# A change to a kernel

A Trainium2 kernel in raw Bass. Each change is traced through the code before it is run; then its result is given, and at the end why.

## The inputs

From the reference program:

~~~python
D_MODEL = 2048
BATCH = 1
SEQ = 256
DEPTH = 1
MEM_LEN = 256
HEAD_DIM = 128
D_MIX = D_MODEL
N_MOBA_HEADS = D_MIX // 2 // HEAD_DIM
MOBA_WIDTH = N_MOBA_HEADS * HEAD_DIM
N_MEM_HEADS = 4
MEM_WIDTH = N_MEM_HEADS * HEAD_DIM
POOL_WIDTH = D_MIX - MOBA_WIDTH - MEM_WIDTH
POOL_WINDOWS = (2, 4, 8, 16)
N_POOL_GROUPS = len(POOL_WINDOWS)
POOL_GROUP_DIM = POOL_WIDTH // N_POOL_GROUPS
MOBA_BLOCK = 256
MOBA_TOPK = 3
QUERY_CHUNK = 32
EPS = 1e-6
IN_SIZES = (MOBA_WIDTH, MOBA_WIDTH, MOBA_WIDTH, MOBA_WIDTH,
            POOL_WIDTH, POOL_WIDTH,
            MEM_WIDTH, MEM_WIDTH)
D_IN = sum(IN_SIZES)
IN_OFFSETS = [int(o) for o in np.cumsum(IN_SIZES)[:-1]]
kernel_name = "hybrid_moba_pool_memory_layer"
_drawn_inputs = setup_inputs
def setup_inputs(seed: int = 0) -> dict:
    key = jax.random.key(seed)
    ks = jax.random.split(key, 11)
    f32 = jnp.float32
    x = jax.random.normal(ks[0], (BATCH, SEQ, D_MODEL), f32)
    mem = jax.random.normal(ks[1], (BATCH, MEM_LEN, D_MODEL), f32)
    norm_g = 1.0 + 0.02 * jax.random.normal(ks[2], (DEPTH, D_MODEL), f32)
    mem_norm_g = 1.0 + 0.02 * jax.random.normal(ks[3], (DEPTH, D_MODEL), f32)
    w_in = jax.random.normal(ks[4], (DEPTH, D_MODEL, D_IN), f32) * D_MODEL ** -0.5
    w_mem_kv = jax.random.normal(ks[5], (DEPTH, D_MODEL, 2 * MEM_WIDTH), f32) * D_MODEL ** -0.5
    w_pool = jax.random.normal(ks[6], (DEPTH, N_POOL_GROUPS, POOL_GROUP_DIM, POOL_GROUP_DIM), f32) * POOL_GROUP_DIM ** -0.5
    pool_scale = 1.0 + 0.1 * jax.random.normal(ks[7], (DEPTH, POOL_WIDTH), f32)
    w_out = jax.random.normal(ks[8], (DEPTH, D_MIX, D_MODEL), f32) * D_MIX ** -0.5
    final_norm_g = 1.0 + 0.02 * jax.random.normal(ks[9], (D_MODEL,), f32)
    return {"x": x, "mem": mem, "norm_g": norm_g, "mem_norm_g": mem_norm_g,
            "w_in": w_in, "w_mem_kv": w_mem_kv, "w_pool": w_pool,
            "pool_scale": pool_scale, "w_out": w_out, "final_norm_g": final_norm_g}
def setup_inputs(seed=0):
    import zlib
    import numpy as np
    out = dict(_drawn_inputs(seed))
    spreads = {}
    factors = {'norm_g': 7.001, 'mem_norm_g': 8.0, 'final_norm_g': 2.789}
    for name, (base, spread) in spreads.items():
        noise = np.random.default_rng([zlib.crc32(name.encode()), seed]).standard_normal(out[name].shape)
        drawn = base * np.exp(spread * noise) if base else spread * noise
        out[name] = __import__('jax').numpy.asarray(drawn.astype(out[name].dtype))
    for name, factor in factors.items():
        out[name] = (out[name] * factor).astype(out[name].dtype)
    return out
~~~

## The kernel

This version passes the check below. Parts that the changes do not touch are left out, as marked.

~~~python
from contextlib import ExitStack
import concourse.bass as bass
from concourse import mybir
F32 = mybir.dt.float32
F32R = mybir.dt.float32r
ALU = mybir.AluOpType
ACT = mybir.ActivationFunctionType
AX = mybir.AxisListType
P = 128
D = 2048
S = 256
M = 256
HD = 128
KT = D // P
COLS = 512
NF = COLS // P
TH = S // P
EPS = 1e-6
SCALE = HD ** -0.5
WINDOWS = (2, 4, 8, 16)
PAD = WINDOWS[-1] // 2
MASKED = -3.0e35
TPP = 2
PPG = KT // TPP
MC = TPP * P
RAW = 8
HALVED = 3
MEM_CHUNKS = (1, 2, 4, 8, 12)
SPLIT = 4
(MK, MV, Q0, Q1, K0, K1, V0, V1, GA0, GA1, U, GP, QM, GM, OUT0) = range(15)
GROUPS = OUT0 + D // COLS
LAST = GROUPS - 1
PIECES = GROUPS * PPG
TOKENS_ON_ROWS = (MV, V0, V1)
CAUSAL_JOBS = {V1: 0, GA0: 1}
MEM_JOB = GM
JOBS = (V1, GA0, GM)
FACTOR = {Q0: SCALE, Q1: SCALE, QM: SCALE, GA0: 0.5, GA1: 0.5, GP: 0.5, GM: 0.5}
BRANCHES = (V1, GA0, GP, GM)
SQUARE_STEPS = {16: (0,), 17: (1,), 18: (2,), 19: (3,), 24: (4,), 25: (5,), 26: (6,), 27: (7,)}
X_FIRST = PPG + 2
X_GAIN, POOL_SCALE = 0, KT
X_MEAN, X_SPREAD = 20, 22
GATES = (GA0, GA1, GP, GM)
def build(nc, x, mem, x_t, mem_head, columns, w_in, w_mem_kv, w_pool, w_out, final_g, out):
    with ExitStack() as ctx:
        def sb(name, shape, dt=F32, stack=ctx):
            return stack.enter_context(nc.sbuf_tensor(name, shape, dt))
        def sem(name):
            return ctx.enter_context(nc.semaphore(name))
        w_raw = sb("w_raw", [P, RAW, TPP, COLS])
        w_hi = sb("w_hi", [P, SPLIT, TPP, COLS], F32R)
        w_lo = sb("w_lo", [P, SPLIT, TPP, COLS], F32R)
        early = ExitStack()
        xT = sb("xT", [P, KT, 2, S], F32R, early)
        early.close()
        w_end = sb("w_end", [P, SPLIT, 2, TPP, COLS], F32R)
        early = ExitStack()
        mem_raw = sb("mem_raw", [P, KT + KT * S], F32, early)
        x_t_raw = sb("x_t_raw", [P, KT, S], F32, early)
        early.close()
        yT = sb("yT", [P, KT, 2, S], F32R)
        sb("past_yT", [P, KT])
        early = ExitStack()
        memT = sb("memT", [P, KT, 2, S], F32R, early)
        early.close()
        early = ExitStack()
        qT = sb("qT", [P, 2 * NF, S], F32, early)
        kT = sb("kT", [P, 2 * NF, S], F32, early)
        early.close()
        x_res = sb("x_res", [P, TH, D])
        early = ExitStack()
        qmT = sb("qmT", [P, NF, S], F32, early)
        early.close()
        v = sb("v", [P, TH, 2 * COLS])
        fg = sb("fg", [P, D])
        mkT = sb("mkT", [P, NF, S])
        mv = sb("mv", [P, TH, COLS])
        early = ExitStack()
        rows = sb("rows", [P, TH, D], F32, early)
# ... lines 81 to 91 left out
        squares = sb("squares", [P, D // 2], F32, early)
        end_scaled = sb("end_scaled", [P, TH, COLS], F32, early)
        early.close()
        probs_end = sb("probs_end", [P, 2 * NF, 2 * S])
        att = sb("att", [P, 2, NF, S])
        part_b = sb("part_b", [P, NF, S])
        gate = sb("gate", [P, NF, S])
        ident = sb("ident", [P, P])
        mask = sb("mask", [P, P])
        ones = sb("ones", [P, P])
        diag = sb("diag", [P, TH, P])
        x_rstd = sb("x_rstd", [P, 1, S])
        mem_rstd = sb("mem_rstd", [P, 1, M])
        cols = sb("cols", [P, KT + NF])
        wp = sb("wp", [P, NF, P])
        inv_cnt = sb("inv_cnt", [P, NF, WINDOWS[-1]])
        nmax = sb("nmax", [P, NF, 2])
        sums = sb("sums", [P, NF, 2])
        rsum = sb("rsum", [P, NF, 2])
        ssq_in = sb("ssq_in", [P, 2, TH, 2])
        ms_in = sb("ms_in", [P, 2, TH])
        rstd_in = sb("rstd_in", [P, 2, TH])
        ssq = sb("ssq", [P, TH, D // COLS])
        sst = sb("sst", [P, TH])
        ms = sb("ms", [P, TH])
        rstd = sb("rstd", [P, TH])
        power = sb("power", [P, 2])
        ps = ctx.enter_context(nc.psum_tensor("ps", [P, 8, 512], F32))
        landed = [sem(f"landed{i}") for i in range(RAW)]
        first_landed = [sem(f"first_landed{i}") for i in range(HALVED)]
        cols_landed = sem("cols_landed")
        mem_first_landed = sem("mem_first_landed")
        wp_landed = sem("wp_landed")
        mem_landed = [sem(f"mem_landed{i}") for i in range(len(MEM_CHUNKS))]
        x_landed = [sem(f"x_landed{i}") for i in range(PPG)]
        rows_landed = [sem(f"rows_landed{i}") for i in range(2 * TH)]
        fg_landed = sem("fg_landed")
        res_landed = sem("res_landed")
        hi_done = sem("hi_done")
        lo_done = sem("lo_done")
        piece_used = sem("piece_used")
# ... lines 133 to 168 left out
        summed = sem("summed")
        sq_done = sem("sq_done")
        weighted = sem("weighted")
        half_used = sem("half_used")
        ms2_ready = sem("ms2_ready")
        rstd2_ready = sem("rstd2_ready")
        end_weighted = sem("end_weighted")
        finished_dve = sem("finished_dve")
        finished_act = sem("finished_act")
        stored = sem("stored")
        dve_self = sem("dve_self")
        end = slice(D - COLS, D)
# ... lines 181 to 183 left out
        out_dram = out[0].rearrange("(h p) d -> h p d", p=P)
        def mem_columns(i):
            return slice(KT + MEM_CHUNKS[i] * S, KT + (*MEM_CHUNKS, KT)[i + 1] * S)
        def mem_t(kt):
            return mem_raw[:, KT + kt * S:KT + (kt + 1) * S]
        def bank0(g):
            return 4 * (g % 2)
        def halves_of(n):
            if LAST * PPG <= n < LAST * PPG + SPLIT:
                return w_end[:, n % SPLIT, 0], w_end[:, n % SPLIT, 1]
            return w_hi[:, n % SPLIT], w_lo[:, n % SPLIT]
        def pieces_to_split(n):
            ahead = n - (LAST * PPG - SPLIT)
            if ahead < 0:
                return range(n + SPLIT, n + SPLIT + 1)
            return range(min(n + SPLIT + ahead, PIECES), min(n + SPLIT + ahead + 2, PIECES))
        block = ctx.enter_context(nc.Block())
        @block.sync
        def _(sp):
            def mem_slices(i):
                sp.dma_start(mem_raw[:, mem_columns(i)], mem_head[:, mem_columns(i)]).then_inc(mem_landed[i], 16)
            def first_half(a):
                sp.dma_start(w_raw[:, a, 0], kv_dram[0, a, :, 0]).then_inc(first_landed[a], 16)
            def second_half(a):
                sp.dma_start(w_raw[:, a, 1], kv_dram[0, a, :, 1]).then_inc(landed[a], 16)
            sp.dma_start(mem_raw[:, 0:KT + S], mem_head[:, 0:KT + S]).then_inc(mem_first_landed, 16)
            second_half(0)
            mem_slices(1)
            first_half(1)
            second_half(1)
            mem_slices(2)
            first_half(2)
            second_half(2)
            for a in range(HALVED, PPG):
                if TPP * a in MEM_CHUNKS:
                    mem_slices(MEM_CHUNKS.index(TPP * a))
                sp.dma_start(w_raw[:, a], kv_dram[0, a]).then_inc(landed[a], 16)
            sp.dma_start(cols[:, :], columns).then_inc(cols_landed, 16)
            for a in range(PPG):
                sp.wait_ge(lo_done, a + 1)
                sp.dma_start(w_raw[:, a], kv_dram[1, a]).then_inc(landed[a], 16)
                sp.dma_start(x_t_raw[:, TPP * a:TPP * (a + 1)], x_t[:, TPP * a:TPP * (a + 1)]
                             ).then_inc(x_landed[a], 16)
            sp.dma_start(wp[:, :, :], w_pool).then_inc(wp_landed, 16)
            with sp.Fori(0, OUT0 - Q0) as g:
                for a in range(PPG):
                    sp.wait_ge(lo_done, g * PPG + (PPG + a + 1))
                    sp.dma_start(w_raw[:, a], in_dram[bass.ds(g, 1), a].rearrange("g p t c -> p (g t) c")
                                 ).then_inc(landed[a], 16)
            with sp.Fori(0, GROUPS - OUT0) as g:
                for a in range(PPG):
                    sp.wait_ge(lo_done, g * PPG + ((OUT0 - 1) * PPG + a + 1))
                    sp.dma_start(w_raw[:, a], out_w_dram[bass.ds(g, 1), a].rearrange("g p t c -> p (g t) c")
                                 ).then_inc(landed[a], 16)
            for h in range(TH):
                for i in range(3):
                    c = slice(i * COLS, (i + 1) * COLS)
                    sp.wait_ge(finished_dve, 3 * h + i + 1)
                    sp.dma_start(out_dram[h, :, c], x_res[:, h, c]).then_inc(stored, 16)
                sp.wait_ge(finished_act, h + 1)
                sp.dma_start(out_dram[h, :, D - COLS:], end_scaled[:, h]).then_inc(stored, 16)
            sp.wait_ge(stored, 16 * 4 * TH)
        @block.gpsimd
        def _(pool):
            pool.memset(ones[:, :], 1.0).then_inc(ones_ready, 1)
            pool.memset(ident[:, :], 0.0).then_inc(pool_self, 1)
            pool.memset(mask[:, :], 0.0).then_inc(pool_self, 1)
            pool.memset(power[:, :], -0.5).then_inc(consts_ready, 1)
            pool.wait_ge(pool_self, 2)
            pool.affine_select(out=ident[:, :], in_=ident[:, :], compare_op=ALU.not_equal, fill=1.0, base=0,
                               pattern=[[-1, P]], channel_multiplier=1).then_inc(consts_ready, 1)
            pool.affine_select(out=mask[:, :], in_=mask[:, :], compare_op=ALU.is_ge, fill=MASKED, base=0,
                               pattern=[[-1, P]], channel_multiplier=1).then_inc(consts_ready, 1)
            for t in range(WINDOWS[-1]):
                pool.memset(inv_cnt[:, :, t:t + 1], 1.0 / (t + 1)).then_inc(pool_self, 1)
            pool.wait_ge(pool_self, 2 + WINDOWS[-1])
            for i, w in enumerate(WINDOWS):
                pool.memset(inv_cnt[:, i, w - 1:], 1.0 / w).then_inc(consts_ready, 1)
            for i in range(2):
                pool.wait_ge(ms_ready, i + 1)
                pool.tensor_tensor(rstd_in[:, i], ms_in[:, i], power[:, :], ALU.pow).then_inc(rstd_ready, 1)
            pool.wait_ge(evacuated, MK + 1)
            pool.wait_ge(spread_read, 2)
            pool.tensor_tensor(mkT[:, :, :], mkT[:, :, :], mem_rstd[:, :, :].to_broadcast([P, NF, M]),
                               ALU.mult).then_inc(mk_scaled, 1)
            pool.wait_ge(pv_done, 4)
            for buf in (u_pad, sum_a, sum_b):
                pool.memset(buf[:, :, 0:PAD], 0.0).then_inc(pads_zero, 1)
            for i, g in enumerate(GATES):
                pool.wait_ge(gate_tanh, i + 1)
                pool.wait_ge(att_ready, 2 * (i + 1))
                pool.tensor_tensor(gate[:, :, :], gate[:, :, :], att[:, i % 2], ALU.mult).then_inc(gate_att, 1)
            pool.wait_ge(fg_landed, 16)
            for g in range(OUT0, LAST):
                c = (g - OUT0) * COLS
                pool.wait_ge(sq_done, TH * (g - OUT0 + 1))
                for h in range(TH):
                    pool.tensor_tensor(x_res[:, h, c:c + COLS], x_res[:, h, c:c + COLS], fg[:, c:c + COLS],
                                       ALU.mult).then_inc(weighted, 1)
            for h in range(TH):
                pool.wait_ge(ms2_ready, h + 1)
                pool.tensor_tensor(rstd[:, h:h + 1], ms[:, h:h + 1], power[:, 0:1], ALU.pow).then_inc(rstd2_ready, 1)
        @block.tensor
        def _(pe):
            def spread_rstd(bank):
                for h in range(TH):
                    m = pe.matmul(ps[:, bank, h * P:(h + 1) * P], ones[:, :], diag[:, h], start=True, stop=True)
                m.then_inc(spread, 1)
            def rows_are_features(n, moving):
                hi, lo = halves_of(n)
                g, a = divmod(n, PPG)
                for t in range(TPP):
                    kt = a * TPP + t
                    if n < HALVED and t == 1:
                        pe.wait_ge(mem_lo, kt + 1)
                        pe.wait_ge(lo_done, n + 1)
                    for pair in ((0, 1), (2, 3)):
                        for f in pair:
                            pe.matmul(ps[:, bank0(g) + f, :], hi[:, t, f * P:(f + 1) * P], moving[:, kt],
                                      start=(kt == 0), stop=(kt == KT - 1), skip_group_check=True)
                        for f in pair if kt else ():
                            m = pe.matmul(ps[:, bank0(g) + f, 0:S], lo[:, t, f * P:(f + 1) * P], moving[:, kt, 0],
                                          start=False, stop=(kt == KT - 1), skip_group_check=True)
                    if n == 0 and t == 0:
                        pe.wait_ge(first_lo, 1)
                    if kt == 0:
                        for f in range(NF):
                            pe.matmul(ps[:, bank0(g) + f, 0:S], lo[:, t, f * P:(f + 1) * P], moving[:, kt, 0],
                                      start=False, stop=False, skip_group_check=True)
                m.then_inc(piece_used, 1)
            def rows_are_tokens(n, stationary, halves=range(TH)):
                hi, lo = halves_of(n)
                g, a = divmod(n, PPG)
                for t in range(TPP):
                    kt = a * TPP + t
                    for h in halves:
                        acc = ps[:, bank0(g) + h, :]
                        tok = slice(h * P, (h + 1) * P)
                        pe.matmul(acc, stationary[:, kt, 0, tok], hi[:, t, :], start=(kt == 0), stop=False)
                        pe.matmul(acc, stationary[:, kt, 0, tok], lo[:, t, :], start=False, stop=False)
                        m = pe.matmul(acc, stationary[:, kt, 1, tok], hi[:, t, :], start=False, stop=(kt == KT - 1))
                return m
            def scores(g, pair):
                for f in range(2 * pair, 2 * pair + 2):
                    b = bank0(g + 1) + f
                    if g == MEM_JOB:
                        pe.wait_ge(mk_scaled, 1)
                        for h in range(TH):
                            m = pe.matmul(ps[:, b, h * M:(h + 1) * M], qmT[:, f, h * P:(h + 1) * P], mkT[:, f, :],
                                          start=True, stop=True)
                    else:
                        head = NF * CAUSAL_JOBS[g] + f
                        pe.matmul(ps[:, b, 0:P], qT[:, head, 0:P], kT[:, head, 0:P], start=True, stop=True)
                        m = pe.matmul(ps[:, b, P:P + S], qT[:, head, P:S], kT[:, head, :], start=True, stop=True)
                m.then_inc(scores_ready, 1)
            def turn_probs(g, pair):
                pe.wait_ge(probs_ready, 2 * JOBS.index(g) + pair + 1)
                for f in range(2 * pair, 2 * pair + 2):
                    b = bank0(g + 1) + f
                    if g == MEM_JOB:
                        for h in range(TH):
                            for k in range(TH):
                                m = pe.transpose(ps[:, b, k * S + h * P:k * S + (h + 1) * P],
                                                 probs_end[:, f, h * M + k * P:h * M + (k + 1) * P], ident[:, :])
                    else:
                        for c in range(3):
                            m = pe.transpose(ps[:, b, c * P:(c + 1) * P], probs[:, f, c * P:(c + 1) * P], ident[:, :])
                m.then_inc(probs_turned, 1)
            def weigh_values(g, pair):
# ... lines 353 to 355 left out
                for f in range(2 * pair, 2 * pair + 2):
                    b = bank0(g + 1) + f
                    if g == MEM_JOB:
                        for k in range(TH):
                            m = pe.matmul(ps[:, b, 0:S], mv[:, k, f * HD:(f + 1) * HD],
                                          probs_end[:, NF + f, k * S:(k + 1) * S], start=(k == 0), stop=(k == 1))
                    else:
                        c = (NF * CAUSAL_JOBS[g] + f) * HD
                        pe.matmul(ps[:, b, 0:S], v[:, 0, c:c + HD], probsT[:, f, 0:S], start=True, stop=False)
                        m = pe.matmul(ps[:, b, P:S], v[:, 1, c:c + HD], probsT[:, f, S:S + P],
                                      start=False, stop=True)
                m.then_inc(pv_done, 1)
            def keep_warm(count, bank):
                for i in range(count):
                    pe.matmul(ps[:, bank, 0:P], ones[:, :], ones[:, :], start=True, stop=True)
            pe.wait_ge(ones_ready, 1)
            keep_warm(10, 7)
            for n in range(PIECES):
                g, a = divmod(n, PPG)
                if a == 0 and 2 <= g < OUT0 + 2:
                    pe.wait_ge(evacuated, g - 1)
                if a == 0 and g >= OUT0 + 2:
                    pe.wait_ge(summed, g - 1 - OUT0)
                if a == 0 and g - 1 in BRANCHES:
                    pe.wait_ge(att_ready, 2 * (BRANCHES.index(g - 1) + 1))
                if a == 0 and g == Q1:
                    pe.wait_ge(spread_read, 1)
                if g == MK:
                    pe.wait_ge(mem_lo, TPP * (a + 1) if a >= HALVED else TPP * a + 1)
                if g == Q0:
                    pe.wait_ge(x_lo, a + 1)
                if a == 0 and g == V1:
                    pe.wait_ge(spread_read, 2)
                if g >= OUT0 and a % 2 == 0:
                    pe.wait_ge(y_lo, min(a // 2 + 1, len(GATES)))
                if n == 0:
                    pe.wait_ge(first_hi, 1)
                elif n < HALVED:
                    pe.wait_ge(first_lo, n + 1)
                else:
                    pe.wait_ge(lo_done, n + 1)
                if g == LAST:
                    m = rows_are_tokens(n, yT, range(0, 1))
                    if a == PPG - 1:
                        m.then_inc(half_used, 1)
                elif g >= OUT0:
                    rows_are_tokens(n, yT).then_inc(piece_used, 1)
                elif g in TOKENS_ON_ROWS:
                    rows_are_tokens(n, memT if g == MV else xT).then_inc(piece_used, 1)
                else:
                    rows_are_features(n, memT if g == MK else xT)
                if n == X_SPREAD:
                    pe.wait_ge(diag_ready, 1)
                    spread_rstd(7)
                if g == V0 and a == 2:
                    pe.wait_ge(diag_ready, 2)
                    spread_rstd(3)
                if g in JOBS:
                    if a == 0:
                        pe.wait_ge(evacuated, g)
                        scores(g, 0)
                        scores(g, 1)
                    if a == 4:
                        turn_probs(g, 0)
                    if a == 5:
                        turn_probs(g, 1)
                        weigh_values(g, 0)
                    if a == 6:
                        weigh_values(g, 1)
                if g == GP and a == 5:
                    pe.wait_ge(wp_landed, 16)
                    pe.wait_ge(pooled_ready, NF)
                    for i in range(NF):
                        m = pe.matmul(ps[:, bank0(g + 1) + i, 0:S], wp[:, i, :], u_pad[:, i, PAD:], start=True, stop=True)
                    m.then_inc(mixed, 1)
            for a in range(PPG):
                m = rows_are_tokens(LAST * PPG + a, yT, range(1, 2))
            m.then_inc(half_used, 1)
        @block.scalar
        def _(act):
            def split_hi(n):
                if SPLIT <= n < LAST * PPG:
                    act.wait_ge(piece_used, n - SPLIT + 1)
                elif n == LAST * PPG:
                    act.wait_ge(piece_used, OUT0 * PPG)
                elif n >= LAST * PPG + SPLIT:
                    act.wait_ge(piece_used, n - 2 * SPLIT + 1)
                act.wait_ge(landed[n % RAW], 16 * (n // RAW + 1))
                act.activation(halves_of(n)[0], w_raw[:, n % RAW], ACT.Copy).then_inc(hi_done, 1)
            def split_first_hi(n, t):
                if t == 0:
                    act.wait_ge(first_landed[n], 16)
                    act.activation(w_hi[:, n, 0], w_raw[:, n, 0], ACT.Copy).then_inc(first_hi, 1)
                else:
                    act.wait_ge(landed[n], 16)
                    act.activation(w_hi[:, n, 1], w_raw[:, n, 1], ACT.Copy).then_inc(hi_done, 1)
            def square_rows(k):
                i, h, c = k // 4, k // 2 % 2, k % 2
                act.wait_ge(rows_landed[k // 2], 16)
                part = rows[:, h, c * D // 2:(c + 1) * D // 2]
                act.activation(part, part, ACT.Square, accum_out=ssq_in[:, i, h, c:c + 1]).then_inc(squared, 1)
            def mem_to_hi(kts):
                for kt in kts:
                    if kt == 0:
                        act.wait_ge(mem_first_landed, 16)
                    elif kt in MEM_CHUNKS:
                        act.wait_ge(mem_landed[MEM_CHUNKS.index(kt)], 16)
                    act.activation(memT[:, kt, 0], mem_t(kt), ACT.Copy,
                                   scale=mem_raw[:, kt:kt + 1]).then_inc(mem_hi, 1)
            def x_to_hi(b):
                act.wait_ge(x_landed[b], 16)
                for kt in (2 * b, 2 * b + 1):
                    m = act.activation(xT[:, kt, 0], x_t_raw[:, kt], ACT.Copy,
                                       scale=cols[:, X_GAIN + kt:X_GAIN + kt + 1])
                m.then_inc(x_hi, 1)
            def exps(g, pair):
# ... lines 472 to 475 left out
                for f in range(2 * pair, 2 * pair + 2):
                    for h in range(TH):
                        c, w = (h * M, M) if g == MEM_JOB else (h * P, P + h * P)
                        dst = probs_end if g == MEM_JOB else probs
                        m = act.activation(dst[:, f, c:c + w], ps[:, bank0(g + 1) + f, c:c + w], ACT.Exp,
                                           scale=rstd_in[:, 0, h:h + 1],
                                           bias=nmax[:, f, h:h + 1], accum_out=sums[:, f, h:h + 1])
                m.then_inc(exp_done, 1)
            def copy_probsT(g, pair):
                j = 2 * JOBS.index(g) + pair
                act.wait_ge(probs_turned, j + 1)
                w = 2 * S if g == MEM_JOB else S + P
                b = bank0(g + 1) + 2 * pair
                dst = probs_end[:, NF + 2 * pair:NF + 2 * pair + 2] if g == MEM_JOB else probsT[:, 2 * pair:2 * pair + 2]
                act.activation(dst[:, :, 0:w], ps[:, b:b + 2, 0:w], ACT.Copy).then_inc(probsT_ready, 1)
            def copy_att(g, pair):
                j = JOBS.index(g)
                act.wait_ge(pv_done, 2 * j + pair + 1)
                if g == MEM_JOB:
                    act.wait_ge(y_ready, 2)
                b = bank0(g + 1) + 2 * pair
                act.activation(att[:, min(j, 1), 2 * pair:2 * pair + 2], ps[:, b:b + 2, 0:S],
                               ACT.Copy).then_inc(att_ready, 1)
            def square_sum(h, c, i):
                if sq_count[0]:
                    act.wait_ge(sq_done, sq_count[0])
                act.activation(squares[:, 0:c.stop - c.start], x_res[:, h, c], ACT.Square, scale=D ** -0.5,
                               accum_out=ssq[:, h, i:i + 1]).then_inc(sq_done, 1)
                sq_count[0] += 1
            sq_count = [0]
# ... lines 506 to 513 left out
            for n in range(PIECES):
# ... lines 515 to 542 left out
                if g in JOBS:
# ... lines 544 to 551 left out
                    if a == 6:
                        copy_att(g, 1)
                if g == GA1 and a == 2:
                    act.wait_ge(scores_ready, 4)
                    for h in range(TH):
                        act.dma_start(x_res[:, h], x_dram[h]).then_inc(res_landed, 16)
                    act.dma_start(fg[:, :], final_g.rearrange("(a d) -> a d", a=1).partition_broadcast(P)
                                  ).then_inc(fg_landed, 16)
                if g == GP and a == 5:
                    act.wait_ge(mixed, 1)
                    act.wait_ge(y_ready, 1)
                    for i in range(NF):
                        m = act.activation(att[:, 0, i], ps[:, bank0(g + 1) + i, 0:S], ACT.Copy,
                                           scale=cols[:, POOL_SCALE + i:POOL_SCALE + i + 1])
                        if i % 2:
                            m.then_inc(att_ready, 1)
                if g in GATES and a == PPG - 1:
                    act.wait_ge(evacuated, g + 1)
                    act.activation(part_b[:, :, :], gate[:, :, :], ACT.Tanh).then_inc(gate_tanh, 1)
                if g - 1 in GATES:
                    i = GATES.index(g - 1)
                    if a == 1:
                        act.wait_ge(y_ready, i + 1)
                        act.activation(yT[:, NF * i:NF * (i + 1), 0], gate[:, :, :], ACT.Copy).then_inc(y_hi, 1)
                if OUT0 <= g < LAST and a == PPG - 1:
                    c = (g - OUT0) * COLS
                    act.wait_ge(summed, g - OUT0 + 1)
                    for h in range(TH):
                        square_sum(h, slice(c, c + COLS), g - OUT0)
            for h in range(TH):
                act.wait_ge(summed, LAST - OUT0 + h + 1)
                square_sum(h, end, LAST - OUT0)
                act.wait_ge(end_weighted, h + 1)
                act.wait_ge(rstd2_ready, h + 1)
                act.activation(end_scaled[:, h], end_scaled[:, h], ACT.Copy, scale=rstd[:, h:h + 1]).then_inc(finished_act, 1)
        @block.vector
        def _(dve):
            steps = [0]
            def settle(ins):
                steps[0] += 1
                ins.then_inc(dve_self, 1)
                dve.wait_ge(dve_self, steps[0])
            def split_lo(n):
                hi, lo = halves_of(n)
                dve.wait_ge(hi_done, n + 1)
                dve.tensor_tensor(lo, w_raw[:, n % RAW], hi.bitcast(F32), ALU.subtract).then_inc(lo_done, 1)
            def mean_square(i):
                dve.wait_ge(squared, 4 * i + 4)
                settle(dve.tensor_reduce(ms_in[:, i], ssq_in[:, i], AX.X, ALU.add))
                dve.tensor_scalar(ms_in[:, i], ms_in[:, i], 1.0 / D, EPS, ALU.mult, ALU.add).then_inc(ms_ready, 1)
            def split_first_lo(n, t):
                if t == 0:
                    dve.wait_ge(first_hi, n + 1)
                    dve.tensor_tensor(w_lo[:, n, 0], w_raw[:, n, 0], w_hi[:, n, 0].bitcast(F32), ALU.subtract
                                      ).then_inc(first_lo, 1)
                else:
                    dve.wait_ge(hi_done, n + 1)
                    dve.tensor_tensor(w_lo[:, n, 1], w_raw[:, n, 1], w_hi[:, n, 1].bitcast(F32), ALU.subtract
                                      ).then_inc(lo_done, 1)
            def mem_to_lo(kts):
                for kt in kts:
                    dve.wait_ge(mem_hi, kt + 1)
                    dve.scalar_tensor_tensor(out=memT[:, kt, 1], in0=mem_t(kt),
                                             scalar=mem_raw[:, kt:kt + 1],
                                             in1=memT[:, kt, 0].bitcast(F32),
                                             op0=ALU.mult, op1=ALU.subtract).then_inc(mem_lo, 1)
            def x_to_lo(b):
                dve.wait_ge(x_hi, b + 1)
                for kt in (2 * b, 2 * b + 1):
                    m = dve.scalar_tensor_tensor(out=xT[:, kt, 1], in0=x_t_raw[:, kt],
                                                 scalar=cols[:, X_GAIN + kt:X_GAIN + kt + 1],
                                                 in1=xT[:, kt, 0].bitcast(F32), op0=ALU.mult, op1=ALU.subtract)
                m.then_inc(x_lo, 1)
            def spread_diag(i):
                dve.wait_ge(rstd_ready, i + 1)
                for h in range(TH):
                    m = dve.tensor_scalar(diag[:, h], ident[:, :], rstd_in[:, i, h:h + 1], None, ALU.mult)
                m.then_inc(diag_ready, 1)
            def evacuate(g):
                if g == MV:
                    dve.tensor_copy(mv[:, :, :], ps[:, bank0(g):bank0(g) + TH, :]).then_inc(evacuated, 1)
                    return
                if g in TOKENS_ON_ROWS:
                    dst = {V0: v[:, :, 0:COLS], V1: v[:, :, COLS:]}[g]
                    for h in range(TH):
                        m = dve.tensor_scalar(dst[:, h], ps[:, bank0(g) + h, :], rstd_in[:, 0, h:h + 1], None, ALU.mult)
                    m.then_inc(evacuated, 1)
                    return
                dst = {MK: mkT, QM: qmT, Q0: qT[:, 0:NF], Q1: qT[:, NF:], K0: kT[:, 0:NF], K1: kT[:, NF:],
                       U: u_pad[:, :, PAD:]}.get(g, gate)
# ... lines 642 to 651 left out
            def scale_max(own):
                dve.tensor_tensor(nmax[:, own, :], nmax[:, own, :], rstd_in[:, 0:1, :].to_broadcast([P, 2, TH]),
                                  ALU.mult).then_inc(max_ready, 1)
            def mask_and_max(g, pair):
                j = 2 * JOBS.index(g) + pair
# ... lines 657 to 670 left out
            def normalise(g, pair):
                j = 2 * JOBS.index(g) + pair
                dve.wait_ge(exp_done, j + 1)
                own = slice(2 * pair, 2 * pair + 2)
                settle(dve.reciprocal(rsum[:, own, :], sums[:, own, :]))
                for h in range(TH):
                    c, w = (h * M, M) if g == MEM_JOB else (h * P, P + h * P)
                    part = (probs_end if g == MEM_JOB else probs)[:, own, c:c + w]
                    m = dve.tensor_tensor(part, part, rsum[:, own, h:h + 1].to_broadcast([P, 2, w]), ALU.mult)
                m.then_inc(probs_ready, 1)
# ... lines 681 to 705 left out
            for n in range(PIECES):
# ... lines 707 to 729 left out
                if n == 31:
                    dve.wait_ge(spread, 1)
                    spread_diag(1)
                if g == V0 and a == 4:
                    dve.wait_ge(spread, 2)
                    dve.tensor_copy(mem_rstd[:, 0, :], ps[:, 3, 0:M]).then_inc(spread_read, 1)
                    for h in range(TH):
                        m = dve.tensor_scalar(mv[:, h], mv[:, h], rstd_in[:, 1, h:h + 1], None, ALU.mult)
                    m.then_inc(mv_scaled, 1)
                if g in JOBS:
# ... lines 740 to 744 left out
                    if a == 2:
                        normalise(g, 1)
                if g == GP and a == 0:
                    pool_windows()
                if g - 1 in GATES:
                    i = GATES.index(g - 1)
                    if a == 1:
                        dve.wait_ge(gate_att, i + 1)
                        dve.scalar_tensor_tensor(out=gate[:, :, :], in0=part_b[:, :, :], scalar=1.0, in1=gate[:, :, :],
                                                 op0=ALU.add, op1=ALU.mult).then_inc(y_ready, 1)
                    if a == 2:
                        dve.wait_ge(y_hi, i + 1)
                        own = slice(NF * i, NF * (i + 1))
                        dve.tensor_tensor(yT[:, own, 1], gate[:, :, :], yT[:, own, 0].bitcast(F32),
                                          ALU.subtract).then_inc(y_lo, 1)
                if OUT0 <= g < LAST and a == PPG - 1:
                    dve.wait_ge(piece_used, n + 1)
                    if g == OUT0:
                        dve.wait_ge(res_landed, 16 * TH)
                    c = (g - OUT0) * COLS
                    dve.tensor_tensor(x_res[:, :, c:c + COLS], ps[:, bank0(g):bank0(g) + TH, :],
                                      x_res[:, :, c:c + COLS], ALU.add).then_inc(summed, 1)
            dve.wait_ge(sq_done, TH * (LAST - OUT0))
            settle(dve.tensor_reduce(sst[:, :], ssq[:, :, 0:LAST - OUT0], AX.X, ALU.add))
            settle(dve.tensor_scalar(sst[:, :], sst[:, :], EPS, None, ALU.add))
            for h in range(TH):
                dve.wait_ge(half_used, h + 1)
                dve.tensor_tensor(x_res[:, h, end], ps[:, bank0(LAST) + h, :], x_res[:, h, end], ALU.add).then_inc(summed, 1)
                dve.wait_ge(summed, LAST - OUT0 + h + 1)
                dve.wait_ge(fg_landed, 16)
                dve.tensor_tensor(end_scaled[:, h], x_res[:, h, end], fg[:, end], ALU.mult).then_inc(end_weighted, 1)
                dve.wait_ge(sq_done, TH * (LAST - OUT0) + h + 1)
                dve.tensor_tensor(ms[:, h:h + 1], sst[:, h:h + 1], ssq[:, h, LAST - OUT0:], ALU.add).then_inc(ms2_ready, 1)
                dve.wait_ge(rstd2_ready, h + 1)
                dve.wait_ge(weighted, TH * (LAST - OUT0))
                for c in range(0, D - COLS, COLS):
                    dve.tensor_scalar(x_res[:, h, c:c + COLS], x_res[:, h, c:c + COLS], rstd[:, h:h + 1], None,
                                      ALU.mult).then_inc(finished_dve, 1)
def kernel(**inputs):
    import numpy as _np
    import concourse.bacc as _bacc
    from concourse import mybir as _mybir
    from concourse.bass_utils import run_bass_kernel_spmd as _run
    def turned(a):
        return a[0].T.reshape(KT, P, S).transpose(1, 0, 2)
    def pieces(w):
        return w[0].reshape(PPG, TPP, P, -1, COLS).transpose(3, 0, 2, 1, 4)
    def column(a):
        return a[0].reshape(-1, P).T
    laid_out = {
        "x": inputs["x"],
        "mem": inputs["mem"],
        "x_t": turned(inputs["x"]),
        "mem_head": _np.concatenate([column(inputs["mem_norm_g"]), turned(inputs["mem"]).reshape(P, KT * M)], axis=1),
        "columns": _np.concatenate([column(inputs["norm_g"]), column(inputs["pool_scale"])], axis=1),
        "w_in": pieces(inputs["w_in"]),
        "w_mem_kv": pieces(inputs["w_mem_kv"]),
        "w_pool": inputs["w_pool"][0].transpose(1, 0, 2),
        "w_out": pieces(inputs["w_out"]),
        "final_norm_g": inputs["final_norm_g"],
    }
    nc = _bacc.Bacc("TRN2", target_bir_lowering=False, num_devices=1)
    arrays, args = {}, []
    for name, a in laid_out.items():
        a = _np.ascontiguousarray(a)
        arrays[f"in_{name}"] = a
        args.append(nc.dram_tensor(f"in_{name}", a.shape, _mybir.dt.from_np(a.dtype), kind="ExternalInput").ap())
    args.append(nc.dram_tensor("out_0", (1, S, D), F32, kind="ExternalOutput").ap())
    build(nc, *args)
    r = _run(nc, [arrays], core_ids=[0])
    return r.results[0]["out_0"]
~~~

## The check

Each version is built for the chip and then run in the instruction-level simulator with its race detector on. The run must end, and the outputs must be finite and agree with the reference within bounds. A version can fail by a data race, a semaphore race, a deadlock, NaN or inf, wrong values, a read of memory that it has not written, or a refusal by the build. The simulator fills memory that was never written with NaN and refuses most reads of bytes that still belong to an earlier tile.

## Change 1, to the kernel above

~~~diff
--- before.py
+++ after.py
@@ -42,6 +42,8 @@
 X_GAIN, POOL_SCALE = 0, KT
 X_MEAN, X_SPREAD = 20, 22
 GATES = (GA0, GA1, GP, GM)
+LAST_PARTS = (slice(0, COLS // 2), slice(COLS // 2, COLS))
+STORED = (slice(0, COLS), slice(COLS, D - COLS))
 def build(nc, x, mem, x_t, mem_head, columns, w_in, w_mem_kv, w_pool, w_out, final_g, out):
     with ExitStack() as ctx:
         def sb(name, shape, dt=F32, stack=ctx):
@@ -111,7 +113,7 @@
         ssq_in = sb("ssq_in", [P, 2, TH, 2])
         ms_in = sb("ms_in", [P, 2, TH])
         rstd_in = sb("rstd_in", [P, 2, TH])
-        ssq = sb("ssq", [P, TH, D // COLS])
+        ssq = sb("ssq", [P, TH, D // COLS + 1])
         sst = sb("sst", [P, TH])
         ms = sb("ms", [P, TH])
         rstd = sb("rstd", [P, TH])
@@ -236,13 +238,10 @@
                     sp.dma_start(w_raw[:, a], out_w_dram[bass.ds(g, 1), a].rearrange("g p t c -> p (g t) c")
                                  ).then_inc(landed[a], 16)
             for h in range(TH):
-                for i in range(3):
-                    c = slice(i * COLS, (i + 1) * COLS)
-                    sp.wait_ge(finished_dve, 3 * h + i + 1)
+                for i, c in enumerate(STORED):
+                    sp.wait_ge(finished_dve, len(STORED) * h + i + 1)
                     sp.dma_start(out_dram[h, :, c], x_res[:, h, c]).then_inc(stored, 16)
-                sp.wait_ge(finished_act, h + 1)
-                sp.dma_start(out_dram[h, :, D - COLS:], end_scaled[:, h]).then_inc(stored, 16)
-            sp.wait_ge(stored, 16 * 4 * TH)
+            sp.wait_ge(stored, 16 * (len(STORED) + 1) * TH)
         @block.gpsimd
         def _(pool):
             pool.memset(ones[:, :], 1.0).then_inc(ones_ready, 1)
@@ -311,7 +310,7 @@
                             pe.matmul(ps[:, bank0(g) + f, 0:S], lo[:, t, f * P:(f + 1) * P], moving[:, kt, 0],
                                       start=False, stop=False, skip_group_check=True)
                 m.then_inc(piece_used, 1)
-            def rows_are_tokens(n, stationary, halves=range(TH)):
+            def rows_are_tokens(n, stationary, halves=range(TH), last=KT - 1):
                 hi, lo = halves_of(n)
                 g, a = divmod(n, PPG)
                 for t in range(TPP):
@@ -321,8 +320,23 @@
                         tok = slice(h * P, (h + 1) * P)
                         pe.matmul(acc, stationary[:, kt, 0, tok], hi[:, t, :], start=(kt == 0), stop=False)
                         pe.matmul(acc, stationary[:, kt, 0, tok], lo[:, t, :], start=False, stop=False)
-                        m = pe.matmul(acc, stationary[:, kt, 1, tok], hi[:, t, :], start=False, stop=(kt == KT - 1))
+                        m = pe.matmul(acc, stationary[:, kt, 1, tok], hi[:, t, :], start=False, stop=(kt == last))
                 return m
+            def last_slices(n, h):
+                hi, lo = halves_of(n)
+                bank = bank0(LAST) + h
+                tok = slice(h * P, (h + 1) * P)
+                for part in LAST_PARTS:
+                    acc = ps[:, bank, part]
+                    for t in range(TPP):
+                        kt = (PPG - 1) * TPP + t
+                        pe.matmul(acc, yT[:, kt, 0, tok], hi[:, t, part], start=False, stop=True,
+                                  skip_group_check=True)
+                        pe.matmul(acc, yT[:, kt, 0, tok], lo[:, t, part], start=False, stop=True,
+                                  skip_group_check=True)
+                        m = pe.matmul(acc, yT[:, kt, 1, tok], hi[:, t, part], start=False, stop=True,
+                                      skip_group_check=True)
+                    m.then_inc(half_used, 1)
             def scores(g, pair):
                 for f in range(2 * pair, 2 * pair + 2):
                     b = bank0(g + 1) + f
@@ -428,9 +442,9 @@
                     for i in range(NF):
                         m = pe.matmul(ps[:, bank0(g + 1) + i, 0:S], wp[:, i, :], u_pad[:, i, PAD:], start=True, stop=True)
                     m.then_inc(mixed, 1)
-            for a in range(PPG):
-                m = rows_are_tokens(LAST * PPG + a, yT, range(1, 2))
-            m.then_inc(half_used, 1)
+            for a in range(PPG - 1):
+                rows_are_tokens(LAST * PPG + a, yT, range(1, 2), KT - TPP - 1)
+            last_slices(LAST * PPG + PPG - 1, 1)
         @block.scalar
         def _(act):
             def split_hi(n):
@@ -579,11 +593,18 @@
                     for h in range(TH):
                         square_sum(h, slice(c, c + COLS), g - OUT0)
             for h in range(TH):
-                act.wait_ge(summed, LAST - OUT0 + h + 1)
-                square_sum(h, end, LAST - OUT0)
+                if h == 0:
+                    act.wait_ge(summed, LAST - OUT0 + 1)
+                    square_sum(0, end, LAST - OUT0)
+                else:
+                    for i, part in enumerate(LAST_PARTS):
+                        act.wait_ge(summed, LAST - OUT0 + 2 + i)
+                        square_sum(1, slice(end.start + part.start, end.start + part.stop), LAST - OUT0 + i)
                 act.wait_ge(end_weighted, h + 1)
                 act.wait_ge(rstd2_ready, h + 1)
                 act.activation(end_scaled[:, h], end_scaled[:, h], ACT.Copy, scale=rstd[:, h:h + 1]).then_inc(finished_act, 1)
+                act.wait_ge(finished_act, h + 1)
+                act.dma_start(out_dram[h, :, end], end_scaled[:, h]).then_inc(stored, 16)
         @block.vector
         def _(dve):
             steps = [0]
@@ -767,19 +788,41 @@
             dve.wait_ge(sq_done, TH * (LAST - OUT0))
             settle(dve.tensor_reduce(sst[:, :], ssq[:, :, 0:LAST - OUT0], AX.X, ALU.add))
             settle(dve.tensor_scalar(sst[:, :], sst[:, :], EPS, None, ALU.add))
+            def add_last(h, part):
+                c = slice(end.start + part.start, end.start + part.stop)
+                dve.tensor_tensor(x_res[:, h, c], ps[:, bank0(LAST) + h, part], x_res[:, h, c], ALU.add).then_inc(summed, 1)
+            def weigh_last(h, part):
+                c = slice(end.start + part.start, end.start + part.stop)
+                return dve.tensor_tensor(end_scaled[:, h, part], x_res[:, h, c], fg[:, c], ALU.mult)
             for h in range(TH):
-                dve.wait_ge(half_used, h + 1)
-                dve.tensor_tensor(x_res[:, h, end], ps[:, bank0(LAST) + h, :], x_res[:, h, end], ALU.add).then_inc(summed, 1)
-                dve.wait_ge(summed, LAST - OUT0 + h + 1)
-                dve.wait_ge(fg_landed, 16)
-                dve.tensor_tensor(end_scaled[:, h], x_res[:, h, end], fg[:, end], ALU.mult).then_inc(end_weighted, 1)
-                dve.wait_ge(sq_done, TH * (LAST - OUT0) + h + 1)
-                dve.tensor_tensor(ms[:, h:h + 1], sst[:, h:h + 1], ssq[:, h, LAST - OUT0:], ALU.add).then_inc(ms2_ready, 1)
+                if h == 0:
+                    dve.wait_ge(half_used, 1)
+                    add_last(0, slice(0, COLS))
+                    dve.wait_ge(summed, LAST - OUT0 + 1)
+                    dve.wait_ge(fg_landed, 16)
+                    weigh_last(0, slice(0, COLS)).then_inc(end_weighted, 1)
+                    dve.wait_ge(sq_done, TH * (LAST - OUT0) + 1)
+                    dve.tensor_tensor(ms[:, 0:1], sst[:, 0:1], ssq[:, 0, LAST - OUT0:LAST - OUT0 + 1], ALU.add
+                                      ).then_inc(ms2_ready, 1)
+                else:
+                    first, second = LAST_PARTS
+                    dve.wait_ge(half_used, 2)
+                    add_last(1, first)
+                    dve.wait_ge(summed, LAST - OUT0 + 2)
+                    weigh_last(1, first)
+                    dve.wait_ge(half_used, 3)
+                    add_last(1, second)
+                    dve.wait_ge(sq_done, TH * (LAST - OUT0) + 2)
+                    settle(dve.tensor_tensor(sst[:, 1:2], sst[:, 1:2], ssq[:, 1, LAST - OUT0:LAST - OUT0 + 1], ALU.add))
+                    dve.wait_ge(summed, LAST - OUT0 + 3)
+                    weigh_last(1, second).then_inc(end_weighted, 1)
+                    dve.wait_ge(sq_done, TH * (LAST - OUT0) + 3)
+                    dve.tensor_tensor(ms[:, 1:2], sst[:, 1:2], ssq[:, 1, LAST - OUT0 + 1:], ALU.add).then_inc(ms2_ready, 1)
                 dve.wait_ge(rstd2_ready, h + 1)
                 dve.wait_ge(weighted, TH * (LAST - OUT0))
-                for c in range(0, D - COLS, COLS):
-                    dve.tensor_scalar(x_res[:, h, c:c + COLS], x_res[:, h, c:c + COLS], rstd[:, h:h + 1], None,
-                                      ALU.mult).then_inc(finished_dve, 1)
+                for c in STORED:
+                    dve.tensor_scalar(x_res[:, h, c], x_res[:, h, c], rstd[:, h:h + 1], None, ALU.mult
+                                      ).then_inc(finished_dve, 1)
 def kernel(**inputs):
     import numpy as _np
     import concourse.bacc as _bacc
~~~

### Trace

1. The hunks in order.
- Constants: `LAST_PARTS` = columns 0:256 and 256:512; `STORED` = 0:512 and 512:1536.
- `ssq` grows from [P, 2, 4] to [P, 2, 5].
- Sync: two stores per h on `finished_dve`; the `end_scaled` store and the `finished_act` wait leave; final wait on `stored` changes.
- PE: `rows_are_tokens` gets `last` for the `stop` flag.
- PE: new `last_slices`, writing `ps[:, bank, part]` and incrementing `half_used` per part.
- PE tail: seven pieces for h=1 through `rows_are_tokens`, then `last_slices(n, 1)`.
- Scalar tail: h=1 squares in two parts; stores `end_scaled` itself after waiting on `finished_act`.
- Vector tail: `add_last`, `weigh_last`, h=1 split in two; the final scaling follows `STORED`.

2. Numbers. KT=16, PPG=8, OUT0=14, GROUPS=18, LAST=17, LAST−OUT0=3. `bank0(17)` = 4, so h=0 uses bank 4 and h=1 uses bank 5. `end` is 1536:2048.

3. Accumulation in bank 5. The tail loop runs a=0..6, n=136..142, kt=0..13; `start=(kt == 0)` on the first matmul over `ps[:, 5, :]`, `stop` at kt=`KT - TPP - 1`=13. `last_slices(143, 1)` adds kt=14 and 15 with `start=False, stop=True`. Does the stop at kt=13 break the sum? The Trainium skill, PSUM — Partial Sum Buffer, states that `last_mm` has no observable effect and the written bits stay set until the next `first_mm` on that bank. All 512 columns have their bits set, so the twelve new matmuls add. `halves_of(143)` gives slot 143 % 4 = 3 of `w_hi`/`w_lo`, the slot already waited for by `lo_done` ≥ 144 in the main loop. Each part gets three terms per kt with `hi[:, t, part]` of [128, 256]. The sum is complete.

4. `half_used`. Main loop, n=143, h=0: value 1. First part of `last_slices`: 2. Second part: 3. The vector waits are 1, 2, 3, and each increment sits on a matmul of one in-order stream, so each value has one meaning.

5. PSUM accesses in the tail. For h=0, `add_last(0, slice(0, COLS))` reads bank 4 after `half_used` ≥ 1, while PE goes on into bank 5 only: different banks, and no later PE write hits bank 4.
For h=1, `dve.wait_ge(half_used, 2)` is followed by `add_last(1, first)`, which reads `ps[:, 5, 0:256]` on all 128 partitions. What does PE do at that moment? After `m.then_inc(half_used, 1)` for the first part, the loop `for part in LAST_PARTS` goes straight to six matmuls into `ps[:, 5, 256:512]`. `last_slices` holds no `pe.wait_ge`, and the PE stream has none after it starts. Is the vector read held until those six finish? The only wait for `half_used` ≥ 3 comes after `add_last(1, first)` and `weigh_last(1, first)`. The waits ahead of it in the h=0 trip (`rstd2_ready` ≥ 1, `weighted` ≥ 6, `sq_done` ≥ 7) descend from `half_used` ≥ 1 and earlier groups, not from the second part. So a VectorE read of columns 0:256 and TensorE writes of columns 256:512 of bank 5, same quadrants, have no order between them. The columns are disjoint, but the Trainium skill, PSUM — Partial Sum Buffer, states that two engines on one bank and quadrant collide even at disjoint columns, and that the guard must be by bank. This is an unordered PSUM bank conflict. Whether they overlap in time depends on how long the h=0 trip keeps the vector engine busy; the missing order is there on every schedule.

6. `summed`. Three increments from groups 14..16, then h=0 gives 4, first part 5, second part 6. Scalar waits: 3+1=4, 3+2+0=5, 3+2+1=6. Vector waits: 4 before `weigh_last(0, ...)`, 5 before `weigh_last(1, first)`, 6 before `weigh_last(1, second)`. Each read of `x_res` follows its add.

7. `sq_done` and `ssq`. Six increments from groups 14..16. h=0 writes `ssq[:, 0, 3]` (7); h=1 writes `ssq[:, 1, 3]` (8) and `ssq[:, 1, 4]` (9). Vector reads `ssq[:, 0, 3:4]` after 7, `ssq[:, 1, 3:4]` after 8, `ssq[:, 1, 4:]` after 9, all [P, 1]. `ssq[:, 0, 4]` is never written; the reduce takes `0:3` only and no slice for h=0 reaches index 4. `square_sum` chains its writes to `squares` by `act.wait_ge(sq_done, sq_count[0])`. The update of `sst[:, 1:2]` is wrapped in `settle`, so `ms[:, 1:2]` reads the new value. Growth of `ssq` is 8 bytes per partition.

8. `end_scaled[:, 1]`. `weigh_last(1, first)` carries no increment; `end_weighted` reaches 2 on `weigh_last(1, second)`. Is the first half complete when the scalar engine reads it? Between the two stands `settle` on the `sst` add, a wait on a later vector instruction; the vector queue is strict FIFO, and the scalar wait on `end_weighted` ≥ 2 comes behind both. `squares` and `end_scaled` are allocated in one `early` stack, side by side, so the square outputs do not touch it. `fg` was waited for by `fg_landed` ≥ 16 in the h=0 trip.

9. Stores. `finished_dve`: two per h, values 1..4; sync waits 2h+i+1 = 1, 2, 3, 4, with the same `STORED` slices. The scalar engine waits `finished_act` ≥ h+1 on its own activation before its DMA, which replaces the wait removed from sync. `stored` collects four sync DMAs and two scalar DMAs: 96. The final wait is 16·3·2 = 96; the old one was 16·4·2 = 128 for eight DMAs. Only the full total is waited for. Columns 0:512, 512:1536, 1536:2048 cover each row once. A DMA from the scalar queue is a plain SBUF to DRAM copy without cast, legal on HWDGE.

10. Deadlock. Scalar h=1 needs `summed` 5; vector gives it after `half_used` 2 and `rstd2_ready` 1, which needs `sq_done` 7 from scalar h=0. Vector waits `sq_done` 8 only after `add_last(1, second)`, so `summed` 6 is issued first and `sq_done` 9 follows. GpSimd gives `rstd2_ready` 2 after `ms2_ready` 2. The chain ends without a cycle.

11. Weighing. Counts, shapes, first writes and the arithmetic hold. Whether the builder accepts `stop=True` on repeated matmuls under `skip_group_check=True` cannot be shown from printed lines, and the verdict does not rest on it. The one fault found is step 5: `add_last(1, first)` reads bank 5 while the second part of `last_slices` may write bank 5, with nothing ordering them. The forecast is a data race reported as a PSUM bank conflict on bank 5; a pass would need a detector that compares only byte ranges, since the columns are disjoint.

Verdict before the run: it fails with a data race (chance of passing: 22 in 100).

### Result

The version failed with a data race.

~~~text
PsumBankConflict: PSUM bank conflict (core 0): DVE READ(ps) and the earlier PE WRITE(ps) both use PSUM bank 5, partitions 0-31, and nothing orders them: the earlier instruction is PE instruction #2192 and engine DVE is only synchronized with PE instructions through #2186.
Prior Instruction I-2743 :  PE Matmult out=[dt.float32@ps_set+2816:[[4096, 128], [1, 256]]] in=[dt.float32r@w_hi_set+3840:[[4096, 128], [1, 256]], dt.float32r@yT_set+8064:[[8192, 128], [1, 128]]] start_tensor_calc=False stop_tensor_calc=True tile_size=(128, 128) tile_position=(0, 0)  update:S[half_used]++1
Current Instruction I-3972 : DVE TensorTensor wait:S[half_used]>=2 out=[dt.float32@x_res_set+3584:[[4096, 128], [1, 256]]] in=[dt.float32@ps_set+2560:[[4096, 128], [1, 256]], dt.float32@x_res_set+3584:[[4096, 128], [1, 256]]] op=AluOpType.add  update:S[summed]++1
~~~

## Trying a fix

Step 5 found this fault. PE I-2743 writes bank 5 columns 256:512, the second part; DVE I-3972, `add_last(1, first)`, waits only for `half_used` 2 and reads columns 0:256. Giving each part its own bank orders nothing away and keeps the overlap.

~~~diff
--- before.py
+++ after.py
@@ -325,17 +325,15 @@
             def last_slices(n, h):
                 hi, lo = halves_of(n)
-                bank = bank0(LAST) + h
+                a = n % PPG
                 tok = slice(h * P, (h + 1) * P)
-                for part in LAST_PARTS:
-                    acc = ps[:, bank, part]
+                for i, part in enumerate(LAST_PARTS):
+                    acc = ps[:, bank0(LAST) + h + i, part]
                     for t in range(TPP):
-                        kt = (PPG - 1) * TPP + t
-                        pe.matmul(acc, yT[:, kt, 0, tok], hi[:, t, part], start=False, stop=True,
-                                  skip_group_check=True)
-                        pe.matmul(acc, yT[:, kt, 0, tok], lo[:, t, part], start=False, stop=True,
-                                  skip_group_check=True)
-                        m = pe.matmul(acc, yT[:, kt, 1, tok], hi[:, t, part], start=False, stop=True,
-                                      skip_group_check=True)
-                    m.then_inc(half_used, 1)
+                        kt = a * TPP + t
+                        pe.matmul(acc, yT[:, kt, 0, tok], hi[:, t, part], start=(kt == 0), stop=False)
+                        pe.matmul(acc, yT[:, kt, 0, tok], lo[:, t, part], start=False, stop=False)
+                        m = pe.matmul(acc, yT[:, kt, 1, tok], hi[:, t, part], start=False, stop=(kt == KT - 1))
+                    if a == PPG - 1:
+                        m.then_inc(half_used, 1)
             def scores(g, pair):
                 for f in range(2 * pair, 2 * pair + 2):
@@ -443,7 +441,6 @@
                         m = pe.matmul(ps[:, bank0(g + 1) + i, 0:S], wp[:, i, :], u_pad[:, i, PAD:], start=True, stop=True)
                     m.then_inc(mixed, 1)
-            for a in range(PPG - 1):
-                rows_are_tokens(LAST * PPG + a, yT, range(1, 2), KT - TPP - 1)
-            last_slices(LAST * PPG + PPG - 1, 1)
+            for a in range(PPG):
+                last_slices(LAST * PPG + a, 1)
         @block.scalar
         def _(act):
@@ -791,5 +788,6 @@
             def add_last(h, part):
                 c = slice(end.start + part.start, end.start + part.stop)
-                dve.tensor_tensor(x_res[:, h, c], ps[:, bank0(LAST) + h, part], x_res[:, h, c], ALU.add).then_inc(summed, 1)
+                bank = bank0(LAST) + h + (part.start > 0)
+                dve.tensor_tensor(x_res[:, h, c], ps[:, bank, part], x_res[:, h, c], ALU.add).then_inc(summed, 1)
             def weigh_last(h, part):
                 c = slice(end.start + part.start, end.start + part.stop)
~~~

The first part stays in bank 5 and the second accumulates in bank 6 from its own start, so the early vector read shares no bank with later matmuls. Bank 6 was last filled by group 13, and group 15 waited for its evacuation. `half_used` still reaches 3, and no memory is added. The remaining risk is a fault in the tail's waits that the bank conflict hid; the recounted semaphores show none, so a pass is likely. Chance of passing: 88 in 100.

The patched version passed the check.

The run confirms the fault and the patch, which was not run on a chip. The patch cures it: `last_slices` never writes bank 5 after `half_used` 2, and the early add stays. It gives up 512-column matmuls for h=1 in seven pieces: 42 become 84 of half the width. It also takes one more PSUM bank, and every call of `rows_are_tokens` now takes the default of `last`. That `evacuated` ≥ 14, the wait of group 15, means that group 13 has been read out of bank 6 rests on lines of the vector program that are left out; the passing run agrees with it. "Orders nothing away" should read: no order is added.

## Why change 1 failed

The rule comes from the Trainium skill, PSUM — Partial Sum Buffer: two engines on one bank and quadrant must be ordered, even at disjoint columns. Before the change `half_used` reached 2 only on the last matmul into bank 5, so the wait in front of the vector add covered every write there.

A chip would be harmed whenever the two overlap in time: the same page gives a `PSUM_COLLISION` error and wrong data for the reader (not run).

The trace in hindsight. Step 5 decided it, and its finding holds. The result settles both doubts of step 11: the build accepted the repeated `stop=True` under `skip_group_check=True`, and the detector compares by bank and quadrant, not by byte range. The patched version no longer needs that flag in `last_slices`: each part has its own start and stop.

To carry over. When a matmul result is split by columns so that a reader can start on the first part early, check which bank the remaining matmuls write: each matmul into the bank and quadrants it reads must be ordered with the read, either by the reader's wait or by a wait of the matmul for the read, or the later part must go to another bank.
